# A change to a kernel

A Trainium2 kernel in raw Bass. Each change is traced through the code before it is run; then its result is given, and at the end why.

## The inputs

From the reference program:

~~~python
D_MODEL = 1024
BATCH = 1
SEQ = 256
DEPTH = 2
HEAD_DIM = 64
POOL_WIDTH = D_MODEL // 4
POOL_WINDOWS = (2, 4, 8, 16)
N_POOL_GROUPS = len(POOL_WINDOWS)
POOL_GROUP_DIM = POOL_WIDTH // N_POOL_GROUPS
CONV_WIDTH = (3 * D_MODEL) // 8
CONV_KERNEL = 31
SGU_WIDTH = D_MODEL - POOL_WIDTH - CONV_WIDTH
SGU_HEADS = SGU_WIDTH // HEAD_DIM
CHUNK = 128
D_MIX = POOL_WIDTH + CONV_WIDTH + SGU_WIDTH
D_IN = POOL_WIDTH + 2 * CONV_WIDTH + 2 * SGU_WIDTH
D_FF = ((8 * D_MODEL // 3 + 127) // 128) * 128
N_EXPERTS = 8
TOP_K = 2
D_FF_EXPERT = 7 * D_MODEL // 2
N_MOD = 6
EPS = 1e-6
CTX_LEN = 256
GRID_W = 64
HG_WIDTH = D_MODEL // 2
HG_DIM = 128
HG_HEADS = HG_WIDTH // HG_DIM
CHUNK_2 = 64
DA_WIDTH = D_MODEL // 4
DA_HEADS = 4
DA_V = DA_WIDTH // DA_HEADS
DA_QK = DA_V // 2
DA_QK_WIDTH = DA_HEADS * 2 * DA_QK
Q_BLOCK = 128
ROPE_THETA = 10000.0
ROPE_AXIS_DIM = DA_QK // 2
FT_WIDTH = D_MODEL // 4
FT_GROUPS = 4
MIX_WIDTH = HG_WIDTH + DA_WIDTH + FT_WIDTH
def setup_inputs(seed=0):
    out = dict(first_inputs(seed))
    for name, value in second_inputs(seed + 1).items():
        if name != "x":
            out[name + "_2"] = value
    return out
def setup_inputs(seed=0):
    import zlib
    import numpy as np
    out = dict(_drawn_inputs(seed))
    spreads = {}
    factors = {'conv_b': 5.903,
     'conv_ln_b': 4.011,
     'router_b': 4.011,
     'norm_g_2': 3.037,
     'hg_lb_logits_2': 8.0,
     'hg_onorm_2': 8.0,
     'da_subln_2': 8.0}
    for name, (base, spread) in spreads.items():
        noise = np.random.default_rng([zlib.crc32(name.encode()), seed]).standard_normal(out[name].shape)
        drawn = base * np.exp(spread * noise) if base else spread * noise
        out[name] = __import__('jax').numpy.asarray(drawn.astype(out[name].dtype))
    for name, factor in factors.items():
        out[name] = (out[name] * factor).astype(out[name].dtype)
    return out
~~~

## The kernel

This version passes the check below. Parts that the changes do not touch are left out, as marked.

~~~python
import math
from contextlib import ExitStack
import numpy as np
import concourse.bass as bass
from concourse import mybir
ALU = mybir.AluOpType
ACT = mybir.ActivationFunctionType
F32 = mybir.dt.float32
U8 = mybir.dt.uint8
I32 = mybir.dt.int32
AX_X = mybir.AxisListType.X
P = 128
D = 1024
KC = D // P
SEQ = 256
TX = SEQ // P
POOL_W, CONV_W, SGU_W = 256, 384, 384
CC = CONV_W // P
TAPS = 31
PAD = TAPS // 2
# ... lines 21 to 26 left out
E_ = 8
FFE = 3584
EPS = 1e-6
SLOTS = 4
HG = 512
# ... lines 32 to 36 left out
ATT_SCALE = 32 ** -0.5
POOL_WINDOWS = (2, 4, 8, 16)
class Count:
    def __init__(self):
        self.n, self.k, self.per, self.it = {}, {}, {}, None
    def up(self, sem, by=1):
        s = id(sem)
        if self.it is None:
            self.n[s] = self.n.get(s, 0) + by
            return self.n[s]
        assert s in self.per, sem
        self.k[s] = self.k.get(s, 0) + by
        return self.it * self.per[s] + (self.n.get(s, 0) + self.k[s])
    def at(self, sem):
        s = id(sem)
        now = self.n.get(s, 0) + self.k.get(s, 0)
        return now if self.it is None else self.it * self.per[s] + now
    def begin(self, it, *per):
        self.it, self.per, self.k = it, {id(s): n for s, n in per}, {}
    def end(self, passes):
        for s, n in self.per.items():
            assert self.k.get(s, 0) == n, (self.k.get(s, 0), n)
# ... lines 59 to 67 stand in the diff
def cover_tiles(T):
    return [(0, t) for t in range(4)] if T == 4 else [(b, t) for t in range(2) for b in range(2)]
# ... lines 70 to 137 left out
def program(nc, a, out, stages):
    ctx = ExitStack()
    with ctx:
        def sb(name, shape, dt=F32):
            return ctx.enter_context(nc.sbuf_tensor("sb_" + name, shape, dt))
        def sem(name):
            return ctx.enter_context(nc.semaphore(name))
        ring = [sb(f"weights{j}", [P, KC, 512]) for j in range(SLOTS)]
        x = sb("x", [P, 4, D])
        hT = sb("hT", [P, KC, 512])
        mixT = sb("mixT", [P, KC, 512])
# ... lines 149 to 151 left out
        ones = sb("ones", [P, P])
# ... lines 153 to 156 left out
        cols = sb("cols", [P, 310])
        conv_cols = sb("conv_cols", [P, 2 * CC, TAPS])
# ... lines 159 to 161 left out
        rows = sb("mod_rows", [P, 512])
# ... lines 163 to 167 left out
        eps = sb("eps", [P, 1])
# ... lines 169 to 178 left out
        PARAMS = 9216
# ... lines 180 to 183 left out
        pool_bd = view(PARAMS + 5120, 4, P)
        sgu_ln = view(PARAMS + 5632, 4, SGU_W)
        glu = view(0, CC, SEQ + 2 * PAD)
        sig = view(860, CC, SEQ)
        conv_y = view(1628, CC, SEQ)
        conv_sq = view(2396, CC, SEQ)
        pool_tok = view(3164, TX, POOL_W)
        diffT = view(3676, 2, SEQ)
# ... lines 192 to 194 left out
        lnw = view(6492, 2, SEQ)
# ... lines 196 to 203 left out
        diag1 = view(7552, KC, P)
# ... lines 205 to 267 left out
        psum = ctx.enter_context(nc.psum_tensor("banks", [P, 8, 512], F32))
        landed = [sem(f"landed{j}") for j in range(7)]
        freed = [sem(f"freed{j}") for j in range(7)]
        cond_in = sem("cond_in")
        x_in = sem("x_in")
        consts_in = sem("consts_in")
# ... lines 274 to 278 left out
        rows_copied = sem("rows_copied")
        mods_turned = sem("mods_turned")
# ... lines 281 to 290 left out
        proj = sem("proj_ready")
        dve_link = sem("dve_link")
        act_link = sem("act_link")
        glu_sig = sem("glu_sig")
        glu_done = sem("glu_done")
        pool_in = sem("pool_in")
        sgu_turned = sem("sgu_turned")
        act_copied = sem("act_copied")
        v_normed = sem("v_normed")
        pool_diff = sem("pool_diff")
        diff_copied = sem("diff_copied")
        pool_out = sem("pool_out")
        sgu_mixed = sem("sgu_mixed")
        sgu_gated = sem("sgu_gated")
        conv_done = sem("conv_done")
# ... lines 306 to 310 left out
        mix_ready = sem("mix_ready")
        w_out_done = sem("w_out_done")
# ... lines 313 to 336 left out
        last_scattered = sem("last_scattered")
        stored = sem("stored")
# ... lines 339 to 344 stand in the diff
        gu_done_e = sem("expert_gu_done")
        silu_done_e = sem("expert_silu_done")
# ... lines 347 to 351 left out
        landed2 = [sem(f"second_landed{j}") for j in range(SLOTS)]
        freed2 = [sem(f"second_freed{j}") for j in range(SLOTS)]
        def landed_of(L):
            return landed if L < 2 else landed2
        def freed_of(L):
            return freed if L < 2 else freed2
        def cond_of(L, s):
            return 0 if L < 2 else 1 + s
        def mods_of_ffn(L):
            gu, down = GU_MODS.get(L, []), DOWN_MODS.get(L, [])
            return gu + [[]] * (11 - len(gu)), down + [[]] * (6 - len(down))
# ... lines 363 to 369 stand in the diff
            return psum[:, u % 2, 0:T * P], psum[:, u % 2, T * P:2 * T * P]
        def gain_cols(L, i):
            lo = 16 * i + KC * L if L < 2 else 32 + KC * (4 * (L - 2) + 2 * i)
            return cols[:, lo:lo + KC]
        def post_cols(L, i):
            lo = 32 + KC * (4 * (L - 2) + 2 * i + 1)
            return cols[:, lo:lo + KC]
        PACKS = [(96, 0), (22, 96), (96, 118), (96, 214)]
        SGU_BANK = (4, 5, 2)
        LOGIT, TOP, EQ1, CUM, SEL1, EQ2, SEL2, SEL, DIFF, EXPD, W1, W2, COMB, POS = range(14)
        loaded = {}
# ... lines 381 to 417 left out
        LAST = 3
# ... lines 419 to 425 stand in the diff
            return psum[:, d, :]
# ... lines 427 to 430 left out
        def fourier_step(L, n):
            return (n % 2, n // 2) if n < 2 * T_OUT[L] else None
        def start_x(L):
            return sum(2 * T_OUT[m] for m in stages if m < L) + (TX if L >= 2 else 0)
# ... lines 435 to 453 left out
        T_OUT = [2, 2, 4, 2]
        slot_k1024 = [w.rearrange("p k n -> p (k n)").rearrange("p (k n) -> p k n", n=D)
                      for w in [r[:, :, :] for r in ring] + moe_ring[SLOTS:]]
        slot_k2048 = [r[:, :, :].rearrange("p k n -> p (k n)").rearrange("p (k n) -> p k n", n=2048) for r in ring]
        slot_gu = [w.rearrange("p k (h n) -> p k h n", h=2) for w in slot_k1024]
        @block.sync
# ... lines 460 to 468 stand in the diff
            turn = [0, 0]
            def next_slot():
                g = int(L >= 2)
                turn[g] += 1
                return (turn[g] - 1) % SLOTS
            def plain(src):
                j, k = next_slot(), src.shape[1]
                h = (k + 1) // 2
                claim(j)
                for lo, hi in ((0, h), (h, k)):
                    sp.dma_start(ring[j][:, lo:hi, 0:src.shape[2]], src[:, lo:hi, :]).then_inc(landed_of(L)[j], 16)
                c.up(freed_of(L)[j])
            def mods(loads):
                for M, n in loads:
                    j, (g, r) = next_slot(), divmod(n, 4)
                    claim(j)
                    for kk in range(2):
                        sp.dma_start(slot_k2048[j][:, kk, :], ada[M][:, 2 * r + kk, g * 2048:(g + 1) * 2048])\
                            .then_inc(landed_of(L)[j], 16)
                    c.up(freed_of(L)[j])
            def ffn(gate, up, down):
                with_gu, with_down = mods_of_ffn(L)
                for b in range(11):
                    j = next_slot()
                    claim(j)
                    sp.dma_start(ring[j][:, :, 0:GU], gate[:, :, b * GU:(b + 1) * GU]).then_inc(landed_of(L)[j], 16)
                    sp.dma_start(ring[j][:, :, GU:512], up[:, :, b * GU:(b + 1) * GU]).then_inc(landed_of(L)[j], 16)
# ... lines 496 to 531 left out
            for n, name in enumerate(("c", "c_2", "c_ctx_2")):
                src = a[name] if len(a[name].shape) == 1 else a[name][0]
# ... lines 534 to 538 left out
            for row, n, src in ((0, 0, a["mix_norm_g"]), (16, 0, a["ffn_norm_g"]), (0, 1, a["pool_scale"]),
                                (4, 1, a["conv_b"]), (10, 1, a["conv_ln_g"]), (16, 1, a["conv_ln_b"]),
                                (0, 2, a["ada_b"]), (0, 3, a["b_mod_2"])):
                src = src.rearrange("l (k p) -> (l k) p", p=P)
                const(packs[row:row + src.shape[0], n, :], src, consts_in)
            const(packs[32:96, 0, :], a["norm_g_2"].rearrange("l n (k p) -> (l n k) p", p=P), consts_in)
            for l in range(2):
                const(conv_raw[0:TAPS, l * CONV_W:(l + 1) * CONV_W], a["conv_w"][l], consts_in)
            mods([(0, n) for n in range(2, 4)])
            def late_consts():
                const(band, a["k_band"].rearrange("(t p) g n -> p t (g n)", p=P))
                const(sgu_raw, a["sgu_w"].rearrange("l h p q -> p (l h) q"))
                const(sgu_bias[0:1, :], a["sgu_b"].rearrange("(o l) h p -> o (l h p)", o=1))
                for l in range(2):
                    for n, name in enumerate(("sgu_ln_g", "sgu_ln_b")):
                        const(sgu_ln[:, 2 * l + n, :], a[name][l:l + 1, :].to_broadcast((P, SGU_W)))
                sp.wait_ge(pool_cleared, 1)
                for l in range(2):
# ... lines 557 to 562 stand in the diff
                const(mask_words[:, :], a["k_masks"])
                const(x[:, 2:4, :], a["ctx_2"][0].rearrange("(t p) n -> p t n", p=P))
# ... lines 565 to 578 stand in the diff
                        if L == 2:
                            sp.wait_ge(freed[j], c.at(freed[j]) - 3 * E_ * (BATCHES - 1) + 1)
                        plain(w_in2[l][:, :, lo:lo + 512])
                    sp.wait_ge(x_ready, start_x(L))
                    for dst, src in ((dft_tok, a["k_dft_tok"].rearrange("(t p) n -> p t n", p=P)),
# ... lines 584 to 587 left out
                        sp.dma_start(dst, src).then_inc(params2_in, 16)
                    if l:
                        src = a["hg_lb_logits_2"].rearrange("(o d) l n -> o (d l n)", o=1).to_broadcast((P, 4 * HG))
                        sp.dma_start(bounds.rearrange("p d l n -> p (d l n)"), src).then_inc(params2_in, 16)
# ... lines 592 to 608 left out
                sp.dma_start(out[0, t * P:(t + 1) * P, :], x[:, t, :]).then_inc(stored, 16)
            sp.wait_ge(stored, 16 * TX)
# ... lines 611 to 617 stand in the diff
            owed = []
            def tag(ins):
                if owed:
                    ins.then_inc(owed.pop(0), 1)
                return ins
            def pay(bank):
                while owed:
                    tag(pe.matmul(psum[0:1, bank, 510:512], ones[:, 0:1], ones[:, 0:2], start=True, stop=True))
            def transpose(dst, src, n=P):
                return pe.transpose(dst, src, ident[0:n, 0:n])
            turns = [0, 0]
            def take(L):
                g = int(L >= 2)
                j = turns[g] % SLOTS
                turns[g] += 1
                pe.wait_ge(landed_of(L)[j], c.up(landed_of(L)[j], 32))
                return j
            def mods_load(L, r, bank):
                j = take(L)
                for kk in range(2):
                    for q in range(4):
                        k = 2 * r + kk
                        mm = pe.matmul(psum[32 * q:32 * q + 32, bank, :], cond[:, k, :],
                                       slot_k2048[j][:, kk, q * 512:(q + 1) * 512], start=(k == 0), stop=(k == KC - 1))
                        if (kk, q) != (1, 3):
                            tag(mm)
                if r == 3:
                    mm.then_inc(rows_ready, 1)
                else:
                    tag(mm)
                owed.append(freed_of(L)[j])
            def mods_turn(M, g, bank):
                pe.wait_ge(rows_copied, c.up(rows_copied))
                for q in range(4):
                    lo = turned_at(M, g) + 12 * q
                    ins = pe.matmul(psum[:, bank, lo:lo + 12], rows[:, q * P:(q + 1) * P], strip_sel[:, :],
                                    start=True, stop=True)
# ... lines 655 to 668 stand in the diff
                    mm = pe.matmul(psum[:, first_bank + h, :], ones[:, :],
                                   diag[:, 4 * h:4 * h + 4, :].rearrange("p k f -> p (k f)"),
# ... lines 671 to 674 left out
            def turn_tile(t, bank, src=None):
                pe.wait_ge(xn_ready, c.up(xn_ready))
                for k in range(KC):
                    tr = transpose(psum[:, bank + k // 4, (k % 4) * P:(k % 4 + 1) * P],
                                   (xn[:, t % 2, :] if src is None else src)[:, k * P:(k + 1) * P])
                    if k < KC - 1:
                        tag(tr)
                tr.then_inc(xn_turned, 1)
            def tile_in():
                pe.wait_ge(hT_act, c.up(hT_act))
                pe.wait_ge(hT_dve, c.up(hT_dve))
            def project_T(L, chunks, T, place, sem):
                j = take(L)
                for ch in range(chunks):
                    for k in range(KC):
                        mm = pe.matmul(place(ch), ring[j][:, k, ch * P:(ch + 1) * P], hT[:, k, 0:T * P],
                                       start=(k == 0), stop=(k == KC - 1))
                        if k < KC - 1:
# ... lines 693 to 703 stand in the diff
                    mm.then_inc(sem, 1)
                owed.append(freed_of(L)[j])
# ... lines 706 to 715 stand in the diff
                    tr = transpose(psum[:, 2 + h // 4, (h % 4) * P:(h % 4 + 1) * P], sgu_raw[:, L * SGU_HEADS + h, :])
# ... lines 717 to 733 stand in the diff
                    dst = psum[:, SGU_BANK[n // 2], (n % 2) * SEQ:(n % 2 + 1) * SEQ]
                    pe.matmul(dst, v_n[:, t, j * P:(j + 1) * P],
                              sgu_wT[:, 2 * j:2 * j + 2, :].rearrange("p h q -> p (h q)"), start=True, stop=False)
# ... lines 737 to 753 stand in the diff
                    for n in range(2):
                        for k in range(KC):
                            mm = pe.matmul(psum[:, out_bank(L, n, t), :], mixT[:, k, t * P:(t + 1) * P], ring[j[n]][:, k, :],
                                           start=(k == 0), stop=(k == KC - 1))
                            if k < KC - 1:
                                tag(mm)
                            if t and n and k == 3:
                                if t >= 2:
                                    tile_in()
                                turn_tile(t - 1, 4)
                        mm.then_inc(w_out_done, 1)
                        if t == T_OUT[L] - 1:
                            owed.append(freed_of(L)[j[n]])
                tile_in()
            def mixer2(L):
                W = T_OUT[L]
                units = [(t, h) for t in range(W) for h in range(HEADS)]
                tiles = [0]
# ... lines 772 to 777 left out
                def attend(u):
# ... lines 779 to 782 left out
                    for m in range(2):
                        r, ch = 32 * ((2 * h + m) % 4), (2 * h + m) // 4
# ... lines 785 to 810 left out
                def tile(j, t, turned=None):
                    dst = tile_bank()
# ... lines 813 to 821 left out
                    mm.then_inc(proj, 1)
                def fourier(half, n):
                    dst = tile_bank()
# ... lines 825 to 832 left out
                    mm.then_inc(proj, 1)
# ... lines 834 to 864 left out
                for h in range(HEADS):
                    dst = tile_bank()[:, 0:W * P]
# ... lines 867 to 871 left out
                    mm.then_inc(proj, 1)
# ... lines 873 to 907 left out
                def level(n, d, lv):
                    t = SCAN[n][d]
                    dst, k, q = level_bank(d, lv), k_dec[:, n % 2, d, :], q_dec[:, n % 2, d, :]
# ... lines 911 to 991 left out
            def ffn(L, T):
# ... lines 993 to 995 left out
                def ride(loads):
                    for M, n in loads:
                        mods_load(L, n % 4, 6)
                        if n % 4 == 3:
                            waiting.append((M, n // 4))
                def turn_waiting():
                    while waiting:
                        mods_turn(*waiting.pop(0), 7)
# ... lines 1004 to 1104 left out
            def route_positions():
# ... lines 1106 to 1111 left out
                pe.matmul(psum[:, 7, 2 * E_:3 * E_], ones[:, :], sel[1], start=False, stop=True).then_inc(positions, 1)
# ... lines 1113 to 1124 left out
            def scatter(done=scattered):
# ... lines 1126 to 1130 left out
                for t in range(TX):
                    for ab in range(2):
                        for n in range(2):
                            rows = slice(64 * n, 64 * n + 64)
# ... lines 1135 to 1228 left out
            pe.wait_ge(consts_in, CONSTS)
            for n, (height, lo) in enumerate(PACKS):
                tr = transpose(psum[:, 6, lo:lo + height], packs[0:height, n, :], height)
            for n in range(2 * CC):
                tr = transpose(psum[:, 7, n * TAPS:(n + 1) * TAPS], conv_raw[0:TAPS, n * P:(n + 1) * P], TAPS)
            tr.then_inc(packs_turned, 1)
            turn_tile(0, 4)
            turn_tile(1, 1)
            pe.wait_ge(ones_set, 1)
            mods_load(0, 2, 0)
            mods_load(0, 3, 0)
            mods_turn(0, 0, 3)
            tile_in()
            tile_in()
# ... lines 1243 to 1253 stand in the diff
                    tile_in()
                    route_logits(1)
# ... lines 1256 to 1262 left out
                    turn_tile(2, 4, ctx_n[:, 0, :])
                    scatter(last_scattered)
                    tile_in()
# ... lines 1266 to 1276 left out
        def _(act):
            c = Count()
            def link(ins, sem=None):
                sem = sem or act_link
                ins.then_inc(sem, 1)
                act.wait_ge(sem, c.up(sem))
            def copy_rows(bank):
                act.wait_ge(rows_ready, c.up(rows_ready))
                act.activation(rows[:, :], psum[:, bank, :], ACT.Copy).then_inc(rows_copied, 1)
# ... lines 1286 to 1296 left out
            def square(src, junk, at, done=ss_ready):
                act.activation(junk, src, ACT.Square, accum_out=st[:, at:at + 1]).then_inc(done, 1)
# ... lines 1299 to 1306 left out
            def y_square(done, t, n, bank):
# ... lines 1308 to 1312 left out
                else:
                    act.activation(st[:, YR + t:YR + t + 1], st[:, YS + 2 * t + 1:YS + 2 * t + 2], ACT.Sqrt, bias=first,
                                   scale=1.0 / D).then_inc(root_ready, 1)
# ... lines 1316 to 1322 left out
            def out_norm(L):
                for t in range(T_OUT[L]):
                    if L >= 2:
                        y_square(w_out_done, t, 0, out_bank(L, 0, t))
                        if t:
                            norm_copy(L, 1, t - 1, 4)
                        y_square(w_out_done, t, 1, out_bank(L, 1, t))
                        x_root(t, junk_of[2])
                    else:
                        c.up(w_out_done, 2)
                        if t:
                            norm_copy(L, 1, t - 1, 4)
                        x_root(t, junk_of[L])
            def mixer1(L):
# ... lines 1337 to 1346 stand in the diff
                act.wait_ge(proj, c.up(proj, 3))
                act.activation(uT[:, 0:2, :].rearrange("p c t -> p (c t)"), psum[:, 0, :], ACT.Copy)
                act.activation(uT[:, 2, :], psum[:, 1, 0:SEQ], ACT.Copy).then_inc(act_copied, 1)
                act.wait_ge(sgu_turned, c.up(sgu_turned))
# ... lines 1351 to 1372 stand in the diff
                    g, b = 96 + 10 + 3 * L + ch, 96 + 16 + 3 * L + ch
                    ins = act.activation(mixT[:, 2 + ch, 0:SEQ], conv_y[:, ch, :], ACT.Silu,
                                         bias=cols[:, b:b + 1], scale=cols[:, g:g + 1])
                ins.then_inc(mix_ready, 1)
                copy_gate(0, 4)
                out_norm(L)
            def mixer2(L):
                W = T_OUT[L]
                units = W * HEADS
                def copied(dst, f):
                    act.wait_ge(proj, c.up(proj))
                    act.activation(dst, psum[:, tiles[0] % 2, 0:dst.shape[1]], f).then_inc(in_copied, 1)
                    tiles[0] += 1
                def attention(u):
                    if 0 <= u - 1 < units:
                        act.wait_ge(attn_wT, c.up(attn_wT))
                        n = 4 if (u - 1) // HEADS < TX else 2
                        act.activation(wT[:, (u - 1) % 2, 0:n, :].rearrange("p k q -> p (k q)"),
                                       psum[:, 6, 0:n * P], ACT.Copy).then_inc(attn_wT_sb, 1)
                    if u < units:
                        act.wait_ge(attn_max, c.up(attn_max))
                        N = 512 if u // HEADS < TX else SEQ
                        for m in range(2):
                            ins = act.activation(probs[:, m, 0:N], psum[:, 2 + 2 * (u % 2) + m, 0:N], ACT.Exp,
                                                 bias=st[:, NMX + m:NMX + m + 1], scale=ATT_SCALE,
                                                 accum_out=st[:, DEN + m:DEN + m + 1])
                        ins.then_inc(attn_exp, 1)
                    if 2 <= u < units + 2 and (u - 2) % HEADS == HEADS - 1:
                        act.wait_ge(attn_o, c.up(attn_o, HEADS))
                        act.activation(od_tok[:, (u - 2) // HEADS, :], psum[:, 7, 0:256], ACT.Copy).then_inc(attn_o_sb, 1)
                tiles = [0]
# ... lines 1404 to 1455 left out
                for n, step in enumerate(SCAN):
                    if n:
                        for d in range(2):
                            act.wait_ge(kd_turned[d], c.up(kd_turned[d]))
                            act.activation(kd_tok[:, d, :], turn_bank(d), ACT.Copy).then_inc(kd_ready[d], 1)
# ... lines 1461 to 1574 left out
            act.wait_ge(cond_in, COND)
# ... lines 1576 to 1578 left out
            act.wait_ge(x_in, X_IN)
            for t in range(TX):
                deviation(t, junk_of[0])
            copy_rows(0)
# ... lines 1583 to 1586 left out
            for L in stages:
# ... lines 1588 to 1591 left out
                if L == 1:
                    norm_copy(1, 1, 1, 4)
# ... lines 1594 to 1600 stand in the diff
                            moe(batch)
                    act.wait_ge(mods_ready, c.up(mods_ready))
# ... lines 1603 to 1608 left out
                else:
                    ffn(L, T_OUT[L])
        @block.vector
        def _(dve):
            c = Count()
            TT = dve.tensor_tensor
            TS = dve.tensor_scalar
            STT = dve.scalar_tensor_tensor
            def link(ins, sem=None):
                sem = sem or dve_link
                ins.then_inc(sem, 1)
                dve.wait_ge(sem, c.up(sem))
            def mods_to_columns(M, groups, bank):
                for g in groups:
                    lo = turned_at(M, g)
                    at = lambda ap: ap.rearrange("p (b q) s -> p q b s", q=4)
                    bias = cols[:, 118 + 48 * M + 16 * g:118 + 48 * M + 16 * (g + 1)].rearrange("p (n o) -> p n o", o=1)
                    ins = TT(at(modcol[:, M % 2, 16 * g:16 * (g + 1), :]),
                             psum[:, bank, lo:lo + 48].rearrange("p (q b s) -> p q b s", q=4, b=4),
                             at(bias.to_broadcast((P, 16, 3))), ALU.add)
                link(ins)
# ... lines 1630 to 1634 left out
            def gate_columns(L, i):
                for s in range(1 if L < 2 else 2):
                    m = modcol[:, L % 2, 24 * i:24 * i + 24, cond_of(L, s)]
                    if L < 2:
                        ins = dve.tensor_copy(gcol[:, L % 2, i, s, :], m[:, 16:24])
                    else:
                        ins = TT(gcol[:, L % 2, i, s, :], m[:, 16:24], post_cols(L, i), ALU.mult)
                return ins
            def head_columns():
                dve.wait_ge(mods_turned, c.up(mods_turned))
# ... lines 1645 to 1653 left out
            def diagonal(dst, L, i, s):
                g = gcol[:, L % 2, i, s, :].rearrange("p (k o) -> p k o", o=1)
                TT(dst, ident[:, :].rearrange("p (o f) -> p o f", o=1).to_broadcast((P, KC, P)),
                   g.to_broadcast((P, KC, P)), ALU.mult).then_inc(diag_ready, 1)
# ... lines 1658 to 1689 left out
            def normed_add(t):
                inverse(YR + t)
                STT(x[:, t, :], ybuf[:, t, :], st[:, YR + t:YR + t + 1], x[:, t, :], ALU.mult, ALU.add).then_inc(x_ready, 1)
                c.up(x_ready)
            def out_norm(L):
                dve.wait_ge(gate_ready, c.up(gate_ready, max(T_OUT[L] // 2, 1)))
                for t in range(T_OUT[L]):
                    step = gated_add if L < 2 else gate_half
                    step(w_out_done, t, 0, out_bank(L, 0, t))
                    if t:
                        norm_copy(L, 1, t - 1, 4)
                    step(w_out_done, t, 1, out_bank(L, 1, t))
# ... lines 1702 to 1704 left out
            def mixer1(L):
                dve.wait_ge(proj, c.up(proj, 2))
                dve.wait_ge(glu_sig, c.up(glu_sig))
                dve.memset(glu[:, :, 0:PAD], 0.0)
# ... lines 1709 to 1719 stand in the diff
                    dve.wait_ge(late_in, LATE)
                for t in range(TX):
                    v = psum[:, 4 + t, 0:SGU_W]
                    link(TS(v_n[:, t, :], v, st[:, AGG + 2 * t:AGG + 2 * t + 1], st[:, VR + t:VR + t + 1],
                            ALU.subtract, ALU.mult))
# ... lines 1725 to 1744 stand in the diff
                    t, j = n // CC, n % CC
                    for h in range(2):
                        r = slice(64 * h, 64 * h + 64)
# ... lines 1748 to 1772 stand in the diff
                copied = c.at(in_copied)
                c.up(in_copied, len(FIRST_TILES[L]))
# ... lines 1775 to 1809 left out
                def forget(d, t):
# ... lines 1811 to 1813 left out
                    TS(f, f, -1.0, 1.0, ALU.mult, ALU.add).then_inc(forget_ready, 1)
                def attention_max(u):
# ... lines 1816 to 1819 left out
                    TS(st[:, NMX:NMX + 2], st[:, MX:MX + 2], -ATT_SCALE, None, ALU.mult).then_inc(attn_max, 1)
                def attention_weights(u):
# ... lines 1822 to 1826 left out
                    STT(weights[:, u % 2, 0:N], probs[:, 1, 0:N], st[:, RDEN + 1:RDEN + 2], weights[:, u % 2, 0:N],
                        ALU.mult, ALU.add).then_inc(attn_w, 1)
# ... lines 1829 to 1883 left out
                def level(n, d, lv):
# ... lines 1885 to 1903 left out
                    dst = whole(n, d) if lv == 0 else products(d, 2 * m)
# ... lines 1905 to 1958 left out
            def ffn(L, T):
# ... lines 1960 to 1969 left out
                groups = [(M, n // 4) for loads in sum(mods_of_ffn(L), []) for M, n in loads if n % 4 == 3]
                if groups:
                    dve.wait_ge(mods_turned, c.up(mods_turned, len(groups)))
# ... lines 1973 to 1991 left out
            def route():
# ... lines 1993 to 1997 left out
                bias = router_bias.rearrange("p (o e) -> p o e", o=1).to_broadcast((P, TX, E_))
# ... lines 1999 to 2010 left out
                TT(R(SEL), R(SEL1), R(SEL2), ALU.add).then_inc(selected, 1)
# ... lines 2012 to 2024 left out
                TS(flag[:, :], rt[:, W1, 0, 1:2], float(CAP), None, ALU.is_gt).then_inc(routed, 1)
# ... lines 2026 to 2096 left out
            dve.wait_ge(x_in, X_IN)
# ... lines 2098 to 2100 left out
            dve.tensor_copy(cols[:, :], psum[:, 6, 0:310])
            dve.tensor_copy(conv_cols[:, :, :].rearrange("p c k -> p (c k)"), psum[:, 7, 0:2 * CC * TAPS]).then_inc(cols_ready, 1)
# ... lines 2103 to 2106 left out
            for L in stages:
                if L < 2:
                    mixer1(L)
                    out_norm(L)
                    diagonal(diag1 if L == 0 else diag_moe, L, 1, 0)
# ... lines 2112 to 2117 stand in the diff
                    with dve.If(over > 0):
                        for batch in range(1, BATCHES):
                            moe(batch)
                    dve.tensor_copy(st[:, 60:61], eps[:, :]).then_inc(last_y_copied, 1)
# ... lines 2122 to 2125 left out
                    for t in range(TX):
                        inverse(RS + t)
                        STT(x[:, t, :], x[:, t, :], st[:, RS + t:RS + t + 1], final_gain, ALU.mult, ALU.mult)\
# ... lines 2129 to 2142 left out
        def _(pool):
# ... lines 2144 to 2147 left out
            pool.memset(ones[:, :], 1.0).then_inc(ones_set, 1)
            pool.memset(pool_bd, 0.0).then_inc(pool_cleared, 1)
# ... lines 2150 to 2176 left out
~~~

## The check

Each version is built for the chip and then run in the instruction-level simulator with its race detector on. The run must end, and the outputs must be finite and agree with the reference within bounds. A version can fail by a data race, a semaphore race, a deadlock, NaN or inf, wrong values, a read of memory that it has not written, or a refusal by the build. The simulator fills memory that was never written with NaN and refuses most reads of bytes that still belong to an earlier tile.

## Change 1, to the kernel above

~~~diff
--- before.py
+++ after.py
@@ -59,9 +59,9 @@
             self.n[s] = self.n.get(s, 0) + n * passes
         self.it, self.per, self.k = None, {}, {}
 MOD_GROUPS = 3
-MIXER_MODS = {0: (0, (1, 2)), 1: (2, (1, 2))}
+MIXER_MODS = {0: (0, (1, 2)), 1: (2, (2,))}
 GU_MODS = {0: [[], [(1, 0), (1, 1)]] + [[(1, n)] for n in range(2, 11)], 2: [[(3, n)] for n in range(11)]}
-DOWN_MODS = {0: [[(1, 11)]] + [[(2, n)] for n in range(4)], 2: [[(3, 11)]]}
+DOWN_MODS = {0: [[(1, 11), (2, 0)], [(2, 1), (2, 2)], [(2, 3), (2, 4)], [(2, 5), (2, 6)], [(2, 7)]], 2: [[(3, 11)]]}
 FIRST_TILES = {2: [(0, 2), (0, 3), (1, 2), (0, 0), (0, 1), (1, 3), (1, 0), (1, 1)],
                3: [(b, t) for b in range(2) for t in range(4)]}
 TURNED_IN = {2: {2: 0, 3: 1}, 3: {0: 2, 1: 3}}
@@ -339,6 +339,8 @@
         var_ready = sem("var_ready")
         root_ready = sem("root_ready")
         late_in = sem("late_in")
+        rest_in = sem("rest_in")
+        pool_mixed = sem("pool_mixed")
         pool_cleared = sem("pool_cleared")
         ones_set = sem("ones_set")
         router_in = sem("router_in")
@@ -363,7 +365,7 @@
         def mods_of_mixer(L):
             return MIXER_MODS.get(L, (None, ()))
         def turned_at(M, g):
-            return (144 if M == 2 and g == 0 else 0) + 48 * g
+            return (144 if M == 2 and g < 2 else 0) + 48 * g
         def ff_banks(u, T):
             if T == 4:
                 return psum[:, 2 * (u % 2), :], psum[:, 2 * (u % 2) + 1, :]
@@ -419,7 +421,7 @@
         FIRST = {2: 0, 3: 1, 0: 0, 1: 1}
         MX, NMX, DEN, RDEN, LAM, HS = 24, 26, 28, 30, 32, 36
         def out_bank(L, n, t):
-            return (4, 0, 2, 6)[t] + n if L >= 2 and T_OUT[L] == 4 else (4, 6)[t] + n if L >= 2 else (2, 6)[t] + n
+            return (4, 0, 2, 6)[t] + n if L >= 2 and T_OUT[L] == 4 else (4, 6)[t] + n if L >= 2 else ((0, 1), (6, 2))[t][n]
         def down_bank(T, n, t):
             return ((4, 5, 0, 1), (2, 3, 4, 5))[n][t] if T == 4 else 2 + 2 * n + t
         def o_bank(d):
@@ -460,9 +462,11 @@
         def _(sp):
             c = Count()
             L = 0
-            def const(dst, src, sem=late_in):
+            def const_in(dst, src, sem):
                 sp.dma_start(dst, src).then_inc(sem, 16)
                 loaded[id(sem)] = loaded.get(id(sem), 0) + 16
+            def const(dst, src, sem=late_in):
+                const_in(dst, src, sem)
             def claim(j, it=0, step=0):
                 frd = freed_of(L)[j]
                 sp.wait_ge(frd, it + (c.at(frd) + step + 1))
@@ -557,6 +561,8 @@
                     for g in range(4):
                         h = g % 2
                         const(pool_bd[64 * h:64 * h + 64, 2 * l + g // 2, 64 * h:64 * h + 64], a["pool_w"][l, g])
+            def rest_consts():
+                const = lambda dst, src: const_in(dst, src, rest_in)
                 const(final_gain, a["final_norm_g"].rearrange("(o n) -> o n", o=1).to_broadcast((P, D)))
                 const(later[:, :], a["k_later"])
                 const(eye[:, :], a["k_eye"])
@@ -565,14 +571,19 @@
                 const(rope[:, :, :, :], a["k_rope"].rearrange("(t p) s n -> p t s n", p=P))
             for L in stages:
                 if L < 2:
+                    M, groups = mods_of_mixer(L)
+                    with_in = [(M, 4 * g + r) for g in groups for r in range(4)]
                     for s, (lo, w) in enumerate(C1_COLS):
+                        if s == SLOTS:
+                            mods(with_in[:1])
                         plain(w_in1[L][:, :, lo:lo + w])
                         if L == 0 and s == SLOTS - 1:
                             late_consts()
-                    M, groups = mods_of_mixer(L)
-                    mods([(M, 4 * g + r) for g in groups for r in range(4)])
+                    mods(with_in[1:])
                     for n in range(2):
                         plain(w_out1[L][:, :, n * 512:(n + 1) * 512])
+                    if L == 0:
+                        rest_consts()
                 else:
                     l = L - 2
                     for j, lo in enumerate(C2_COLS[:SLOTS]):
@@ -611,7 +622,7 @@
         def banks(lo, n=1):
             return psum[:, lo, :] if n == 1 else psum[:, lo:lo + n, :]
         PAR2 = {2: 80, 3: 80 + 96} if 2 in stages else {3: 96}
-        COND, X_IN, CONSTS, LATE = (loaded[id(n)] for n in (cond_in, x_in, consts_in, late_in))
+        COND, X_IN, CONSTS, LATE, REST = (loaded[id(n)] for n in (cond_in, x_in, consts_in, late_in, rest_in))
         @block.tensor
         def _(pe):
             c = Count()
@@ -655,14 +666,6 @@
                     if q < 3:
                         tag(ins)
                 ins.then_inc(mods_turned, 1)
-            def mods_window(L, M, groups):
-                for g in groups:
-                    for r in range(4):
-                        mods_load(L, r, g % 2)
-                        if r == 0 and g > groups[0]:
-                            mods_turn(M, g - 1, 3)
-                if groups:
-                    mods_turn(M, groups[-1], 3)
             def spread(first_bank, diag):
                 pe.wait_ge(diag_ready, c.up(diag_ready))
                 for h in range(2):
@@ -693,11 +696,10 @@
                             tag(mm)
                 mm.then_inc(sem, 1)
                 owed.append(freed_of(L)[j])
-            def project(L, w, tiles, place, sem, src=hT):
-                j = take(L)
+            def project(L, j, w, tiles, place, sem):
                 for t in tiles:
                     for k in range(KC):
-                        mm = pe.matmul(place(t), src[:, k, t * P:(t + 1) * P], ring[j][:, k, 0:w],
+                        mm = pe.matmul(place(t), hT[:, k, t * P:(t + 1) * P], ring[j][:, k, 0:w],
                                        start=(k == 0), stop=(k == KC - 1))
                         if k < KC - 1:
                             tag(mm)
@@ -706,10 +708,14 @@
             def mixer1(L):
                 project_T(L, CC, TX, lambda ch: psum[:, ch // 2, (ch % 2) * SEQ:(ch % 2 + 1) * SEQ], proj)
                 project_T(L, CC, TX, lambda ch: psum[:, 2 + ch // 2, (ch % 2) * SEQ:(ch % 2 + 1) * SEQ], proj)
-                project(L, POOL_W, range(TX), lambda t: psum[:, 6 + t, 0:POOL_W], pool_in)
-                project(L, SGU_W, range(TX), lambda t: psum[:, 4 + t, 0:SGU_W], proj)
+                project(L, take(L), POOL_W, range(TX), lambda t: psum[:, 6, t * POOL_W:(t + 1) * POOL_W], pool_in)
+                M, groups = mods_of_mixer(L)
+                v_slot = take(L)
+                mods_load(L, 0, 7)
+                project(L, v_slot, SGU_W, range(TX), lambda t: psum[:, 4 + t, 0:SGU_W], proj)
                 pe.wait_ge(glu_done, c.up(glu_done))
                 project_T(L, CC, TX, lambda ch: psum[:, ch // 2, (ch % 2) * SEQ:(ch % 2 + 1) * SEQ], proj)
+                mods_load(L, 1, 7)
                 if L == 0:
                     pe.wait_ge(late_in, LATE)
                 for h in range(SGU_HEADS):
@@ -717,17 +723,17 @@
                     if h == 0:
                         tag(tr)
                 tr.then_inc(sgu_turned, 1)
-                pe.wait_ge(act_copied, c.up(act_copied))
+                for r in (2, 3):
+                    mods_load(L, r, 7)
+                pe.wait_ge(act_copied, c.up(act_copied, 2))
                 for j in range(2):
                     for t in range(TX):
-                        mm = pe.matmul(psum[:, 6 + j, :], pool_tok[:, t, j * P:(j + 1) * P],
+                        mm = pe.matmul(psum[:, j, :], pool_tok[:, t, j * P:(j + 1) * P],
                                        band[:, t, j * 512:(j + 1) * 512], start=(t == 0), stop=(t == TX - 1))
+                        if (j, t) == (0, 0):
+                            tag(mm)
                 mm.then_inc(pool_diff, 1)
-                pe.wait_ge(diff_copied, c.up(diff_copied))
-                for j in range(2):
-                    mm = pe.matmul(psum[:, 6 + j, 0:SEQ], pool_bd[:, 2 * L + j, :], diffT[:, j, :], start=True, stop=True)
-                mm.then_inc(pool_out, 1)
-                pe.wait_ge(act_copied, c.up(act_copied, 2))
+                pe.wait_ge(act_copied, c.up(act_copied))
                 pe.wait_ge(v_normed, c.up(v_normed))
                 for n in range(TX * CC):
                     t, j = n // CC, n % CC
@@ -737,17 +743,60 @@
                     lo = (L * SGU_HEADS + 2 * j) * P
                     mm = pe.matmul(dst, ones[0:1, :], sgu_bias[0:1, lo:lo + 2 * P], start=False, stop=True)
                 mm.then_inc(sgu_mixed, 1)
-                mods_window(L, *mods_of_mixer(L))
+                mods_turn(M, groups[0], 3)
+                pe.wait_ge(diff_copied, c.up(diff_copied))
+                for j in range(2):
+                    mm = pe.matmul(psum[:, j, 0:SEQ], pool_bd[:, 2 * L + j, :], diffT[:, j, :], start=True, stop=True)
+                mm.then_inc(pool_out, 1)
+                if len(groups) > 1:
+                    mods_load(L, 0, 6)
+                    mods_load(L, 1, 6)
                 pe.wait_ge(conv_done, c.up(conv_done))
                 for ch in range(CC):
-                    mm = pe.matmul(psum[:, 0, 0:SEQ], ones[:, :], conv_y[:, ch, :], start=(ch == 0), stop=(ch == CC - 1))
+                    mm = pe.matmul(psum[:, 7, 0:SEQ], ones[:, :], conv_y[:, ch, :], start=(ch == 0), stop=(ch == CC - 1))
+                    if ch == 0:
+                        tag(mm)
                 mm.then_inc(conv_sum, 1)
+                if len(groups) > 1:
+                    mods_load(L, 2, 6)
+                    mods_load(L, 3, 6)
+                    mods_turn(M, groups[1], 3)
+            def conv_squares():
                 pe.wait_ge(conv_squared, c.up(conv_squared))
                 for ch in range(CC):
-                    mm = pe.matmul(psum[:, 1, 0:SEQ], ones[:, :], conv_sq[:, ch, :], start=(ch == 0), stop=(ch == CC - 1))
+                    mm = pe.matmul(psum[:, 7, 0:SEQ], ones[:, :], conv_sq[:, ch, :], start=(ch == 0), stop=(ch == CC - 1))
                 mm.then_inc(conv_ssum, 1)
+            def out_proj1(L):
+                w = [take(L), take(L)]
+                def rows(t, n, ks):
+                    for k in ks:
+                        mm = pe.matmul(psum[:, out_bank(L, n, t), :], mixT[:, k, t * P:(t + 1) * P], ring[w[n]][:, k, :],
+                                       start=(k == 0), stop=(k == 4))
+                        if k != 4:
+                            tag(mm)
+                    return mm
+                pool, conv, sgu = (0, 1), (2, 3, 4), (5, 6, 7)
+                pe.wait_ge(pool_mixed, c.up(pool_mixed))
+                for t, n in ((0, 0), (0, 1), (1, 0)):
+                    rows(t, n, pool)
+                conv_squares()
+                pe.wait_ge(sgu_gated, c.up(sgu_gated))
+                rows(1, 1, pool)
+                rows(0, 0, sgu)
+                rows(0, 1, sgu)
                 spread(4, diag1)
                 c.up(gate_ready)
+                rows(1, 0, sgu)
+                pe.wait_ge(mix_ready, c.up(mix_ready))
+                for n in range(2):
+                    rows(0, n, conv).then_inc(w_out_done, 1)
+                rows(1, 1, sgu)
+                rows(1, 0, conv).then_inc(w_out_done, 1)
+                owed.append(freed_of(L)[w[0]])
+                turn_tile(0, 4)
+                rows(1, 1, conv).then_inc(w_out_done, 1)
+                owed.append(freed_of(L)[w[1]])
+                tile_in()
             def out_proj(L):
                 j = [take(L), take(L)]
                 for t in range(T_OUT[L]):
@@ -1243,11 +1292,12 @@
             for L in stages:
                 if L < 2:
                     mixer1(L)
-                    pe.wait_ge(mix_ready, c.up(mix_ready))
+                    out_proj1(L)
                 else:
                     mixer2(L)
-                out_proj(L)
+                    out_proj(L)
                 if L == 1:
+                    pe.wait_ge(rest_in, REST)
                     pe.wait_ge(router_in, c.up(router_in, 48))
                     route_logits(0)
                     turn_tile(1, 4)
@@ -1337,10 +1387,8 @@
                 act.wait_ge(proj, c.up(proj, 2))
                 act.activation(sig[:, 0:2, :].rearrange("p c t -> p (c t)"), psum[:, 2, :], ACT.Sigmoid)
                 act.activation(sig[:, 2, :], psum[:, 3, 0:SEQ], ACT.Sigmoid).then_inc(glu_sig, 1)
-                for t in range(TX):
-                    act.wait_ge(pool_in, c.up(pool_in))
-                    ins = act.activation(pool_tok[:, t, :], psum[:, 6 + t, 0:POOL_W], ACT.Copy)
-                ins.then_inc(act_copied, 1)
+                act.wait_ge(pool_in, c.up(pool_in, TX))
+                act.activation(pool_tok.rearrange("p t n -> p (t n)"), psum[:, 6, :], ACT.Copy).then_inc(act_copied, 1)
                 act.wait_ge(var_ready, c.up(var_ready, 2))
                 act.activation(st[:, VR:VR + TX], st[:, AGG + 1:AGG + 2 * TX:2], ACT.Sqrt, bias=eps[:, :])\
                     .then_inc(root_ready, 1)
@@ -1351,22 +1399,25 @@
                 act.activation(sgu_wT[:, 0:4, :].rearrange("p h q -> p (h q)"), psum[:, 2, :], ACT.Copy)
                 act.activation(sgu_wT[:, 4:6, :].rearrange("p h q -> p (h q)"), psum[:, 3, 0:2 * P], ACT.Copy)\
                     .then_inc(act_copied, 1)
+                groups = mods_of_mixer(L)[1]
+                copy_rows(7)
                 act.wait_ge(pool_diff, c.up(pool_diff))
                 for j in range(2):
                     for h in range(2):
                         ins = act.activation(diffT[64 * h:64 * h + 64, j, :],
-                                             psum[64 * h:64 * h + 64, 6 + j, h * SEQ:(h + 1) * SEQ], ACT.Copy)
+                                             psum[64 * h:64 * h + 64, j, h * SEQ:(h + 1) * SEQ], ACT.Copy)
                 ins.then_inc(diff_copied, 1)
                 act.wait_ge(pool_out, c.up(pool_out))
                 for j in range(2):
-                    act.activation(mixT[:, j, 0:SEQ], psum[:, 6 + j, 0:SEQ], ACT.Copy,
-                                   scale=cols[:, 96 + 2 * L + j:97 + 2 * L + j])
-                for g in mods_of_mixer(L)[1]:
-                    copy_rows(g % 2)
+                    ins = act.activation(mixT[:, j, 0:SEQ], psum[:, j, 0:SEQ], ACT.Copy,
+                                         scale=cols[:, 96 + 2 * L + j:97 + 2 * L + j])
+                ins.then_inc(pool_mixed, 1)
                 act.wait_ge(conv_centred, c.up(conv_centred))
                 act.activation(conv_sq, conv_y, ACT.Square).then_inc(conv_squared, 1)
+                if len(groups) > 1:
+                    copy_rows(6)
                 act.wait_ge(conv_ssum, c.up(conv_ssum))
-                act.activation(lnw[:, 1, :], psum[:, 1, 0:SEQ], ACT.Sqrt, bias=eps[:, :], scale=1.0 / CONV_W)\
+                act.activation(lnw[:, 1, :], psum[:, 7, 0:SEQ], ACT.Sqrt, bias=eps[:, :], scale=1.0 / CONV_W)\
                     .then_inc(root_ready, 1)
                 act.wait_ge(conv_normed, c.up(conv_normed))
                 for ch in range(CC):
@@ -1594,7 +1645,7 @@
                     copy_gate_rows()
                     act.wait_ge(route_exp_in, c.up(route_exp_in))
                     act.activation(rt[:, EXPD, :, 0], rt[:, DIFF, :, 0], ACT.Exp).then_inc(route_exp, 1)
-                    act.wait_ge(late_in, LATE)
+                    act.wait_ge(rest_in, REST)
                     over = moe(0)
                     with act.If(over > 0):
                         for batch in range(1, BATCHES):
@@ -1709,11 +1760,28 @@
                 dve.memset(glu[:, :, PAD + SEQ:], 0.0)
                 TT(glu[:, 0:2, PAD:PAD + SEQ], psum[:, 0, :].rearrange("p (c t) -> p c t", c=2), sig[:, 0:2, :], ALU.mult)
                 TT(glu[:, 2, PAD:PAD + SEQ], psum[:, 1, 0:SEQ], sig[:, 2, :], ALU.mult).then_inc(glu_done, 1)
+                dve.wait_ge(glu_done, c.up(glu_done))
+                def taps(some):
+                    for k in some:
+                        for ch in range(CC):
+                            g = glu[:, ch, k:k + SEQ]
+                            w = conv_cols[:, L * CC + ch, k:k + 1]
+                            if k == 0:
+                                ins = TS(conv_y[:, ch, :], g, w, cols[:, 100 + 3 * L + ch:101 + 3 * L + ch], ALU.mult, ALU.add)
+                            else:
+                                dve.wait_ge(dve_link, c.at(dve_link) - (CC - 1))
+                                ins = STT(conv_y[:, ch, :], g, w, conv_y[:, ch, :], ALU.mult, ALU.add)
+                            ins.then_inc(conv_done if (k, ch) == (TAPS - 1, CC - 1) else dve_link, 1)
+                            if (k, ch) != (TAPS - 1, CC - 1):
+                                c.up(dve_link)
+                taps(range(0, 15))
                 for t in range(TX):
                     dve.wait_ge(proj, c.up(proj))
                     link(dve.bn_stats(st[:, BN:BN + 6], psum[:, 4 + t, 0:SGU_W]))
                     dve.bn_aggr(st[:, AGG + 2 * t:AGG + 2 * t + 2], st[:, BN:BN + 6]).then_inc(var_ready, 1)
                     dve.wait_ge(var_ready, c.up(var_ready))
+                c.up(proj)
+                taps(range(15, 18))
                 dve.wait_ge(root_ready, c.up(root_ready))
                 link(dve.reciprocal(st[:, VR:VR + TX], st[:, VR:VR + TX]))
                 if L == 0:
@@ -1725,20 +1793,7 @@
                     link(TT(v_n[:, t, :], v_n[:, t, :], sgu_ln[:, 2 * L, :], ALU.mult))
                     ins = TT(v_n[:, t, :], v_n[:, t, :], sgu_ln[:, 2 * L + 1, :], ALU.add)
                 ins.then_inc(v_normed, 1)
-                c.up(proj)
-                dve.wait_ge(glu_done, c.up(glu_done))
-                for k in range(TAPS):
-                    for ch in range(CC):
-                        g = glu[:, ch, k:k + SEQ]
-                        w = conv_cols[:, L * CC + ch, k:k + 1]
-                        if k == 0:
-                            ins = TS(conv_y[:, ch, :], g, w, cols[:, 100 + 3 * L + ch:101 + 3 * L + ch], ALU.mult, ALU.add)
-                        else:
-                            dve.wait_ge(dve_link, c.at(dve_link) - (CC - 1))
-                            ins = STT(conv_y[:, ch, :], g, w, conv_y[:, ch, :], ALU.mult, ALU.add)
-                        ins.then_inc(conv_done if (k, ch) == (TAPS - 1, CC - 1) else dve_link, 1)
-                        if (k, ch) != (TAPS - 1, CC - 1):
-                            c.up(dve_link)
+                taps(range(18, TAPS))
                 dve.wait_ge(act_copied, c.up(act_copied, 3))
                 dve.wait_ge(sgu_mixed, c.up(sgu_mixed))
                 for n in range(TX * CC):
@@ -1748,25 +1803,28 @@
                         lo = (n % 2) * SEQ + h * P
                         ins = TT(mixT[r, 5 + j, t * P:(t + 1) * P], uT[r, j, t * P:(t + 1) * P],
                                  psum[r, SGU_BANK[n // 2], lo:lo + P], ALU.mult)
+                ins.then_inc(sgu_gated, 1)
                 dve.wait_ge(conv_done, c.up(conv_done))
                 dve.wait_ge(conv_sum, c.up(conv_sum))
-                link(TS(lnw[:, 0, :], psum[:, 0, 0:SEQ], 1.0 / CONV_W, None, ALU.mult))
+                link(TS(lnw[:, 0, :], psum[:, 7, 0:SEQ], 1.0 / CONV_W, None, ALU.mult))
                 def rows_of(i):
                     return lnw[:, i, :].rearrange("p (o t) -> p o t", o=1).to_broadcast((P, CC, SEQ))
                 TT(conv_y, conv_y, rows_of(0), ALU.subtract).then_inc(conv_centred, 1)
                 dve.wait_ge(conv_centred, c.up(conv_centred))
+                M, groups = mods_of_mixer(L)
+                dve.wait_ge(mods_turned, c.up(mods_turned))
+                mods_to_columns(M, groups[:1], 3)
+                if L == 0:
+                    link(gate_columns(0, 0))
+                diagonal(diag1, L, 0, 0)
                 dve.wait_ge(root_ready, c.up(root_ready))
                 link(dve.reciprocal(lnw[:, 1, :], lnw[:, 1, :]))
                 TT(conv_y, conv_y, rows_of(1), ALU.mult).then_inc(conv_normed, 1)
-                M, groups = mods_of_mixer(L)
-                if groups:
-                    dve.wait_ge(mods_turned, c.up(mods_turned, len(groups)))
-                    mods_to_columns(M, groups, 3)
                 if L == 0:
+                    dve.wait_ge(mods_turned, c.up(mods_turned))
+                    mods_to_columns(M, groups[1:], 3)
                     scale_columns(0, 1)
-                    gate_columns(0, 0)
                     link(gate_columns(0, 1))
-                diagonal(diag1, L, 0, 0)
             def mixer2(L):
                 W = T_OUT[L]
                 X = lambda ap: ap.rearrange("p (o n) -> p o n", o=1)
@@ -2112,6 +2170,7 @@
                 else:
                     mixer2(L)
                 if L == 1:
+                    dve.wait_ge(rest_in, REST)
                     norm_copy(1, 1, 1, 4)
                     route()
                     over = moe(0)
~~~

### Trace

1. Hunks in order.
 - `MIXER_MODS[1]` loses group 1. `DOWN_MODS[0]` carries two loads per step, up to (2,7).
 - New semaphores `rest_in`, `pool_mixed`. `turned_at` gives M=2 g<2 an offset of 144. `out_bank` for L<2 becomes ((0,1),(6,2)).
 - SP: late constants are split; one mods load goes before the fifth `plain`.
 - PE: `mods_window` is removed. Pool tokens go to bank 6, mods rows to banks 7 and 6, pool differences and outputs to banks 0/1, conv sums to bank 7. `out_proj1` is new.
 - ACT: one `pool_tok` copy, `copy_rows(7)` and `copy_rows(6)`, a `pool_mixed` increment, `REST` waits.
 - DVE: taps split 0-14, 15-17, 18-30; `sgu_gated` increment; mods columns read in two parts; `REST` wait.

2. Do the load and take orders agree? SP for L=0: columns 0,1,2,3, mods0, column 4, mods1..7, two w_out. PE: T, T, pool, `v_slot = take(L)`, `mods_load(L, 0, 7)`, u by `project_T`, mods1, mods2, mods3, later four more, then `w = [take(L), take(L)]`. The sequences match. Relative to column 0 in slot 0, mods0 is slot 0, column 4 slot 1, mods1..7 slots 2,3,0,1,2,3,0, and w_out slots 1,2.

3. Can a claim starve? Slot 3 (v) is owed after the v projection and paid in `project_T` u. Slot 1 (u) is paid in mods1. Slot 2 (mods1) is paid by the h==0 transpose. Slot 0 (mods3) is paid by `if (j, t) == (0, 0): tag(mm)`. Slot 1 (mods4) is paid in mods5, and slot 2 (mods5) by the ch==0 conv sum. The w_out loads can therefore land, so no cycle appears.

4. Do the counters agree? PE's `act_copied` waits are 2 then 1: `pool_tok` and `uT`, then `sgu_wT`. DVE still counts 3. `proj` gives 1+1+2+1: DVE takes 2, two singles and a bare up; ACT takes 2 and 3. These agree.

5. Split taps: at k=15 the wait is `c.at(dve_link) - (CC - 1)`. The two `link` calls around bn_stats each wait for the whole count, past all k=14 increments, so the old sums are in place. At k=18 the links in the v_n chain do the same.

6. Banks 0/1: pool differences overwrite the u projection after `act_copied` 2; pool outputs follow `diff_copied`; `rows(0, 0, pool)` follows `pool_mixed`. Bank 2 in `rows(1, 1, pool)` follows `sgu_gated`, after DVE's last read of the SGU banks. Bank 7's conv sum follows `mods_turn`, which waits `rows_copied` for `copy_rows(7)`. The squares in bank 7 follow `conv_squared`, itself behind the linked lnw read.

7. Accumulation: `start=(k == 0)`, `stop=(k == 4)`, with order pool 0,1, SGU 5-7, conv 2-4. Each of banks 0, 1, 6 and 2 holds one output group, so no other `first_mm` cuts into one.

8. Bank 3 for L=0. `groups = (1, 2)`. PE issues `mods_turn(M, groups[0], 3)`, which writes columns 48..95 and increments `mods_turned`. Later it issues `mods_turn(M, groups[1], 3)`, which writes columns 96..143 of the same bank on all partitions.
 DVE, after `conv_centred`, executes `dve.wait_ge(mods_turned, c.up(mods_turned))` and `mods_to_columns(M, groups[:1], 3)`, reading bank 3. Does anything make PE's second turn wait for that read? Its wait is `rows_copied`, from ACT's `copy_rows(6)`. ACT gets there after `conv_centred` and the Square. DVE raises `conv_centred` before the bank 3 read, so the chain does not include the read.
 PE's other waits before it are `conv_done`, `diff_copied` and `rows_ready` input loads, all earlier than or independent of the read. `diag_ready`, which would follow it, is waited for only in `spread`, later in PE's stream. The read and the write are unordered.

9. Does it matter that the columns are disjoint? The Trainium skill's PSUM page says two engines on one bank and 32-partition quadrant collide whatever the addresses, with no arbitration. The removed code waited `c.up(mods_turned, len(groups))` before any read, which covered both turns. That protection went with the hunk. This is a PSUM bank conflict.

10. L=1 has one group, (2,), so that hazard does not recur there. Next the FFN of L=0: `ride` does `mods_load(L, n % 4, 6)` for each load and only appends to `waiting` at n%4==3. With the step `[(1, 11), (2, 0)]`, load 11 raises `rows_ready`, then load (2,0) immediately starts writing bank 6 with start=True. `take` waits only for `landed`; `rows_copied` is waited for in `turn_waiting`. The step `[(2, 3), (2, 4)]` crosses a group too. If `ride` receives each list whole, ACT's row copy races with PE's overwrite; the call and ACT's copy are in left-out lines, so this stays a second suspicion.

11. Offsets of the turned groups in the FFN: M=1 uses 0..143 and M=2 g 0,1 uses 144..239, disjoint within bank 7. `mods_of_ffn` sizes are 11 and 6.

12. Constants: `rest_in` is waited for by PE, DVE and ACT before the later stages; `LATE` still covers band, sgu, pool_bd and layer norm. Pool engine readers are in left-out lines.

13. Weighing: the order of waits, slots and values holds in the printed lines. The first fault met is expected in layer 0's mixer: PE's second turn into bank 3 against DVE's read of the first, with no ordering on any schedule. The FFN bank 6 overwrite would come later. The forecast is a data race of the PSUM bank kind.

Verdict before the run: it fails with a data race (chance of passing: 8 in 100).

### Result

The version failed with a data race.

~~~text
PsumBankConflict: PSUM bank conflict (core 0): PE WRITE(banks) and the earlier DVE READ(banks) both use PSUM bank 3, partitions 0-31, and nothing orders them: the earlier instruction is DVE instruction #139 and engine PE is only synchronized with DVE instructions through #138.
Prior Instruction I-15067 : DVE TensorTensor wait:S[mods_turned]>=2 out=[dt.float32@sb_modcol_set+48:[[288, 128], [3, 4], [12, 4], [1, 3]]] in=[dt.float32@banks_set+1584:[[4096, 128], [1, 48]], dt.float32@sb_cols_set+134:[[310, 128], [1, 4], [4, 4], [0, 3]]] op=AluOpType.add  update:S[dve_link]++1
Current Instruction I-1720 :  PE Matmult wait:S[rows_copied]>=3 out=[dt.float32@banks_set+1632:[[4096, 128], [1, 12]]] in=[dt.float32@sb_strip_sel_set:[[12, 128], [1, 12]], dt.float32@sb_mod_rows_set:[[512, 128], [1, 128]]] start_tensor_calc=True stop_tensor_calc=True tile_size=(128, 128) tile_position=(0, 0)  update:S[freed0]++1
~~~

## Trying a fix

Step 8 found it: I-15067 reads `banks` from 1584, bank 3 column 48; I-1720, PE's turn after `rows_copied` 3, writes from 1632, column 96. PE must wait for `diag_ready`, raised after that read. Step 10's likely twin is mended by ending steps at group ends.

~~~diff
--- before.py
+++ after.py
@@ -62,5 +62,5 @@
 MIXER_MODS = {0: (0, (1, 2)), 1: (2, (2,))}
 GU_MODS = {0: [[], [(1, 0), (1, 1)]] + [[(1, n)] for n in range(2, 11)], 2: [[(3, n)] for n in range(11)]}
-DOWN_MODS = {0: [[(1, 11), (2, 0)], [(2, 1), (2, 2)], [(2, 3), (2, 4)], [(2, 5), (2, 6)], [(2, 7)]], 2: [[(3, 11)]]}
+DOWN_MODS = {0: [[(1, 11)], [(2, 0), (2, 1)], [(2, 2), (2, 3)], [(2, 4), (2, 5)], [(2, 6), (2, 7)]], 2: [[(3, 11)]]}
 FIRST_TILES = {2: [(0, 2), (0, 3), (1, 2), (0, 0), (0, 1), (1, 3), (1, 0), (1, 1)],
                3: [(b, t) for b in range(2) for t in range(4)]}
@@ -761,4 +761,5 @@
                     mods_load(L, 2, 6)
                     mods_load(L, 3, 6)
+                    pe.wait_ge(diag_ready, c.at(diag_ready) + 1)
                     mods_turn(M, groups[1], 3)
             def conv_squares():
~~~

`diagonal` follows the linked bank 3 read and needs nothing from PE's second turn, so the wait closes the race without a cycle. `spread` still counts the same increment once. The regrouped loads keep their order and total, and each fourth load stays in its step. A remaining fault in left-out FFN, column or constant lines is the main risk. Chance of passing: 76 in 100.

The patched version passed the check.

The run confirms that bank 3 is now ordered and that nothing left in the patched version fails this check; the patched version was not run on a chip. The `diag_ready` wait cures the fault, though PE need not wait for that increment in particular, as the try said: one raised by the bank 3 read itself would order the pair. The wait gives up overlap: PE issues neither the second turn nor what follows until `diagonal` has finished. The `DOWN_MODS` regrouping, a guess at left-out lines, was not tested alone, so step 10's suspicion stays unproven.

## Why change 1 failed

The deciding rule is from the Trainium skill's PSUM page: TensorE and VectorE accesses to one bank and 32-partition quadrant need ordering even at disjoint columns. Before the change DVE waited for both turns ahead of its first read, so no PE turn was left to meet it. That page says an overlap raises `PSUM_COLLISION` and corrupts reads, so a chip is exposed whenever the two meet.

The trace in hindsight. Steps 8 and 9 decided it, with the pair, the bank, the columns and the missing edge. One detail in step 8 is false: among PE's waits it lists "`rows_ready` input loads". PE raises `rows_ready` and ACT waits for it; the loads that PE waits for are on `landed_of(L)[j]`. The finding stands without it. Step 1's "two loads per step" is also loose: the last list of that `DOWN_MODS[0]`, `[(2, 7)]`, holds one.

The message's `S[freed0]++` on the turn's matmul agrees with step 2, where the last mods load, mods7, sits in slot 0.

Step 10 rested on left-out lines, as it said, and the results do not settle it. In the patched version every list that reaches n%4==3 ends at that load, so the crossing inside one list is absent there. Step 12 left the pool engine's readers open.

To carry over. When one wait for several PSUM writes is split so that the reader starts after the first, check that each later write to the same bank and 32-partition quadrant waits for that read, through a semaphore raised by the read or by a later compute instruction or drain of its engine, directly or along a chain, even where the columns are disjoint.
